# A change to a kernel

A Trainium2 kernel in raw Bass. Each change is traced through the code before it is run; then its result is given, and at the end why.

## The inputs

From the reference program:

~~~python
D_MODEL = 1024
BATCH = 1
SEQ = 512
DEPTH = 2
N_MIXERS = 2
BLOCK_Q = 128
EPS = 1e-6
FOX_HEADS = 16
FOX_HEAD_DIM = D_MODEL // FOX_HEADS
FOX_IN = 3 * D_MODEL + FOX_HEADS
FORGET_BIAS_INIT = 3.0
MLA_HEADS = 16
MLA_Q_RANK = 384
MLA_KV_RANK = 256
MLA_NOPE_DIM = 64
MLA_ROPE_DIM = 32
MLA_V_DIM = 64
MLA_QK_DIM = MLA_NOPE_DIM + MLA_ROPE_DIM
MLA_IN = MLA_Q_RANK + MLA_KV_RANK + MLA_ROPE_DIM
ROPE_THETA = 10000.0
N_GROUPS = 4
EXPERTS_PER_GROUP = 4
N_EXPERTS = N_GROUPS * EXPERTS_PER_GROUP
TOP_K_IN_GROUP = 2
D_EXPERT = 256
N_FOX_LAYERS = (DEPTH + 1) // 2
N_MLA_LAYERS = DEPTH // 2
DEPTH_2 = 1
CHUNK = 64
MIX_WIDTH = D_MODEL
CONV_WIDTH = MIX_WIDTH // 2
CONV_KSIZE = 31
RW_WIDTH = MIX_WIDTH - CONV_WIDTH
RW_HEAD_DIM = 64
RW_HEADS = RW_WIDTH // RW_HEAD_DIM
LORA_W = 64
LORA_A = 64
LORA_G = 128
RW_PROJ = 3 * RW_WIDTH + LORA_W + LORA_A + LORA_G
IN_PROJ = 2 * CONV_WIDTH + RW_PROJ
PEER_HEADS = 8
PEER_NKEYS = 128
PEER_TOPK = 16
PEER_QDIM = 256
LN_EPS = 1e-5
def setup_inputs(seed=0):
    out = dict(first_inputs(seed))
    for name, value in second_inputs(seed + 1).items():
        if name != "x":
            out[name + "_2"] = value
    return out
def setup_inputs(seed=0):
    import zlib
    import numpy as np
    out = dict(_drawn_inputs(seed))
    spreads = {}
    factors = {'b_ada': 3.082,
     'mix_norm': 7.409,
     'ffn_norm': 3.352,
     'fox_q_norm': 7.809,
     'fox_k_norm': 8.0,
     'mla_q_lat_norm': 8.0,
     'mla_kv_lat_norm': 8.0,
     'mla_q_norm': 8.0,
     'mla_k_norm': 8.0,
     'moe_b_grp': 8.0,
     'moe_b_rt': 8.0,
     'cond_b_2': 5.15,
     'conv_b_2': 8.0,
     'conv_ln_g_2': 55.103,
     'conv_ln_b_2': 200.0,
     'rw_w2_2': 38.852,
     'rw_a0_2': 8.0,
     'rw_kk_2': 61.047,
     'rw_ka_2': 35.507,
     'rw_rk_2': 4.498,
     'rw_lnx_g_2': 64.0,
     'rw_lnx_b_2': 200.0,
     'ln1_b_2': 2.804,
     'ln2_b_2': 2.781}
    for name, (base, spread) in spreads.items():
        noise = np.random.default_rng([zlib.crc32(name.encode()), seed]).standard_normal(out[name].shape)
        drawn = base * np.exp(spread * noise) if base else spread * noise
        out[name] = __import__('jax').numpy.asarray(drawn.astype(out[name].dtype))
    for name, factor in factors.items():
        out[name] = (out[name] * factor).astype(out[name].dtype)
    return out
~~~

## The kernel

This version passes the check below. Parts that the changes do not touch are left out, as marked.

~~~python
import math
from contextlib import ExitStack, contextmanager
import numpy as np
import concourse.bass as bass
from concourse import mybir
F32 = mybir.dt.float32
F32R = mybir.dt.float32r
BF16 = mybir.dt.bfloat16
I32 = mybir.dt.int32
U32 = mybir.dt.uint32
ACT = mybir.ActivationFunctionType
ALU = mybir.AluOpType
# ... lines 13 to 15 left out
TILES = SEQ // P
D = 1024
KD = D // P
BANK = 512
HALF = 256
# ... lines 21 to 24 left out
HEADS = 16
FOX_DK = D // HEADS
DV = 64
Q_RANK, KV_RANK, NOPE, ROPE = 384, 256, 64, 32
# ... lines 29 to 33 left out
class Stage:
    before = None
    def __init__(self, nc, name):
        self.nc, self.name, self.ctx, self.sem_ctx, self.sems = nc, name, ExitStack(), ExitStack(), []
    def sb(self, name, shape, dtype=F32):
        return self.ctx.enter_context(self.nc.sbuf_tensor(f"{self.name}_{name}", list(shape), dtype))
    def ps(self, name, shape, dtype=F32):
        return self.ctx.enter_context(self.nc.psum_tensor(f"{self.name}_{name}", list(shape), dtype))
# ... lines 42 to 48 left out
    def block(self):
        with self.nc.Block() as block:
            if Stage.before is not None:
# ... lines 52 to 58 left out
    def __exit__(self, *error):
        if Stage.before is not None:
            Stage.before.sem_ctx.close()
        Stage.before = self
# ... lines 63 to 68 left out
        cls.before = None
# ... lines 70 to 77 left out
def constants(nc, a, g):
    with Stage(nc, "const") as s:
        loaded = s.sem("loaded")
        with s.block() as block:
            @block.sync
            def _(sp):
                sp.dma_start(g.ident[:], a["ident"]).then_inc(loaded, 16)
# ... lines 85 to 88 left out
def modulation(nc, g, name, c_dram, w_dram, b_dram):
    CH, SLOTS = HALF_ROWS * D // BANK, 3
    with Stage(nc, name) as s:
# ... lines 92 to 95 left out
        ring = s.sb("ring", [P, SLOTS, KD, BANK])
        acc = s.ps("acc", [P, SLOTS, BANK])
# ... lines 98 to 101 left out
        with s.block() as block:
# ... lines 103 to 114 left out
            def _(act):
# ... lines 116 to 118 left out
                with act.Fori(0, CH // SLOTS) as i:
                    for u in range(SLOTS):
                        act.wait_ge(summed, SLOTS * i + u + 1)
                        nc.scalar.copy(mod[:, bass.ds((SLOTS * i + u) * BANK, BANK)], acc[:, u]).then_inc(kept, 1)
# ... lines 123 to 128 left out
            def _(pe):
                pe.wait_ge(rep, 2)
                pe.wait_ge(small, 32)
                with pe.Fori(0, CH // SLOTS) as i:
                    for u in range(SLOTS):
# ... lines 134 to 137 left out
                        nc.tensor.matmul(acc[:, u], ones[:], bias[:, bass.ds((SLOTS * i + u) * BANK, BANK)],
                                         start=False, stop=True).then_inc(summed, 1)
class SideSums:
    RING = 3
    def __init__(self, nc, s, g, w_dram, room, first, count):
        self.nc, self.g, self.w_dram = nc, g, w_dram
        self.first, self.steps = first, KD * count
# ... lines 145 to 174 left out
def normed(nc, g, name, kind, gain=None, first=None, rows_dram=None, late=None, late_bias=None):
    SHIFT, SCALE, HALVES, BANKS = 0, 1, D // BANK, 4
    with Stage(nc, name) as s:
        SLOTS = 2 if rows_dram is None else TILES
# ... lines 179 to 188 left out
        if late is not None:
            sums, bias, ones = s.sb("sums", [P, HALF_ROWS, D]), s.sb("bias", [1, HALF_ROWS, D]), s.sb("ones", [P, P])
            acc = s.ps("acc", [P, BANKS, BANK])
# ... lines 192 to 194 left out
        with s.block() as block:
            @block.sync
            def _(sp):
                if late is not None:
# ... lines 199 to 201 left out
                if gain is not None:
                    sp.dma_start(gain_row[:], gain).then_inc(loaded, 16)
                if rows_dram is not None:
# ... lines 205 to 209 left out
            def _(act):
                def keep_late(n):
                    m = late_rows[n // HALVES] * HALVES + n % HALVES
                    act.wait_ge(summed, n + 1)
                    nc.scalar.copy(g.mod[:].rearrange("p j d -> p (j d)")[:, m * BANK:(m + 1) * BANK], acc[:, n % BANKS]).then_inc(mod_kept, 1)
# ... lines 215 to 220 left out
                if late is not None:
# ... lines 222 to 225 left out
                if late is not None:
# ... lines 227 to 234 left out
            def _(dve):
                then = Chain(dve, order)
                if late is not None:
# ... lines 238 to 252 left out
                if late is not None:
                    dve.wait_ge(mod_kept, HALVES)
                if gain is not None:
# ... lines 256 to 261 left out
                for t in range(TILES):
# ... lines 263 to 271 left out
                    if late is not None and t == 0:
                        dve.wait_ge(mod_kept, 2 * HALVES)
                    nc.vector.tensor_tensor(h[:, t % SLOTS], h[:, t % SLOTS], g.mod[:, SHIFT], ALU.add).then_inc(shifted, 1)
                    if first is not None and t == 0:
# ... lines 276 to 278 left out
            def _(pe):
                if late is not None:
                    for n in range(HALF_ROWS * HALVES):
                        j, columns = late_rows[n // HALVES], slice(n % HALVES * BANK, (n % HALVES + 1) * BANK)
# ... lines 283 to 286 left out
                for t in range(TILES):
# ... lines 288 to 290 left out
                    for k in range(KD):
                        last = nc.tensor.transpose(pt[:, t % 2, k], h[:, t % SLOTS, k * P:(k + 1) * P], g.ident[:])
# ... lines 293 to 305 left out
def project_rows(nc, name, lhs, kc, w_dram, chunks, width, keep=None, gate=None, x=None, alpha=1.0, side=None):
    assert chunks % 2 == 0
    with Stage(nc, name) as s:
# ... lines 309 to 312 left out
        acc = s.ps("acc", [P, 2, TILES, BANK])
# ... lines 314 to 319 left out
        with s.block() as block:
            @block.sync
            def _(sp):
# ... lines 323 to 329 left out
                if side is None:
# ... lines 331 to 349 left out
            def _(act):
# ... lines 351 to 353 left out
                def step(n, u, i):
                    for t in range(TILES):
                        if keep is not None:
# ... lines 357 to 364 left out
                if keep is not None:
# ... lines 366 to 370 left out
            def _(dve):
# ... lines 372 to 374 left out
                def step(n, u, i):
                    for t in range(TILES):
                        if keep is None:
# ... lines 378 to 390 left out
                if keep is None:
# ... lines 392 to 394 left out
                if side is None:
# ... lines 396 to 401 left out
def turn_rows(nc, g, name, rows, chunks, turned):
    with Stage(nc, name) as s:
        pt = s.ps("pt", [P, 4, TILES, P])
        done, kept = s.sem("done"), s.sem("kept")
        with s.block() as block:
            @block.tensor
            def _(pe):
                for c in range(chunks):
                    if c >= 4:
                        pe.wait_ge(kept, c - 3)
                    for t in range(TILES):
                        last = nc.tensor.transpose(pt[:, c % 4, t], rows[:, t, c * P:(c + 1) * P], g.ident[:])
# ... lines 414 to 464 left out
def forget_gates(nc, g, name, w_dram, b_dram, scratch, cum_q, cum_k):
    with Stage(nc, name) as s:
# ... lines 467 to 473 left out
        with s.block() as block:
# ... lines 475 to 484 left out
            def _(pe):
# ... lines 486 to 490 left out
                for t in range(TILES):
                    last = nc.tensor.transpose(turned[:, t], cum[:, t * P:(t + 1) * P], g.ident[:HEADS, :HEADS])
# ... lines 493 to 497 left out
                then(nc.scalar.activation(size[:], z[:], ACT.Abs))
                then(nc.scalar.activation(small[:], size[:], ACT.Exp, scale=-1.0))
                then(nc.scalar.activation(soft[:], small[:], ACT.Ln, bias=1.0))
            @block.vector
            def _(dve):
                then = Chain(dve, order)
                then(nc.vector.memset(ones[:], 1.0))
                dve.wait_ge(loaded, 32)
                dve.wait_ge(summed, 1)
                then(nc.vector.tensor_scalar(z[:], logits[:], b[:], None, ALU.add))
                then(nc.vector.tensor_scalar(low[:], z[:], 0.0, None, ALU.min))
                dve.wait_ge(steps, 3)
                then(nc.vector.tensor_tensor(logs[:], low[:], soft[:], ALU.subtract))
                then(nc.vector.tensor_scalar(z[:], ones[:], 0.0, None, ALU.mult))
                then(nc.vector.tensor_tensor_scan(cum[:], ones[:], logs[:], 0.0, ALU.mult, ALU.add))
                dve.wait_ge(turn, 1)
                then(nc.vector.tensor_copy(cum_q[:], turned[:]))
def attention(nc, g, name, q, k, v, o, dk, side, v_step=DV, v_at=0, cum_q=None, cum_k=None):
    STEPS, LOOP = TILES * HEADS, 2 * TILES
    LOOPS = STEPS // LOOP
    AHEAD = 2
    with Stage(nc, name) as s:
        qs, ks = s.sb("qs", [P, TILES, dk]), s.sb("ks", [P, TILES, dk])
        qT, kT = s.sb("qT", [dk, 2, SEQ]), s.sb("kT", [dk, 2, SEQ])
        z, p = s.sb("z", [P, 2, SEQ]), s.sb("p", [P, 2, SEQ])
        pT = s.sb("pT", [P, 2, TILES, P])
        low, total, inv = s.sb("low", [P, 2]), s.sb("total", [P, TILES]), s.sb("inv", [P, 2])
        tq, tk = s.ps("tq", [dk, SEQ]), s.ps("tk", [dk, SEQ])
        scores, tp = s.ps("scores", [P, 2, SEQ]), s.ps("tp", [P, 2, TILES, P])
        out = s.ps("out", [P, 2, BANK])
        copied, turned, kept = s.sem("copied"), s.sem("turned"), s.sem("kept")
        scored, biased, masked, maxed = s.sem("scored"), s.sem("biased"), s.sem("masked"), s.sem("maxed")
        raised, p_turned, p_kept = s.sem("raised"), s.sem("p_turned"), s.sem("p_kept")
        started = s.sem("started")
        mixed, inverted, done = s.sem("mixed"), s.sem("inverted"), s.sem("done")
        side = side(s)
        def part(start, size):
            return slice(start, start + size) if isinstance(start, int) else bass.ds(start, size)
        def step(k, r):
            return LOOP * k + r, 2 * k + r // TILES, r // TILES % 2, r % TILES
        def slots(slot):
            for n in range(1, STEPS):
                slot((n - 1) // LOOP, (n - 1) % LOOP + 1)
        def exists(k, r):
            return not isinstance(k, int) or LOOP * k + r < STEPS
        with s.block() as block:
            @block.sync
            def _(sp):
                side.move(sp, 0, side.steps)
            @block.gpsimd
            def _(pool):
                with pool.Fori(0, HEADS) as h:
                    pool.wait_ge(turned, h + 1)
                    nc.gpsimd.tensor_copy(qs[:], q[:, :, bass.ds(h * dk, dk)]).then_inc(copied, 1)
                    nc.gpsimd.tensor_copy(ks[:], k[:, :, bass.ds(h * dk, dk)]).then_inc(copied, 1)
            @block.tensor
            def _(pe):
                def turn_head(h):
                    pe.wait_ge(copied, 2 * h + 2)
                    pe.wait_ge(kept, 2 * h + 2)
                    pe.sem_inc(started, 1)
                    for src, dst in ((qs, tq), (ks, tk)):
                        for t in range(TILES):
                            last = nc.tensor.transpose(dst[:, t * P:(t + 1) * P], src[:, t], g.ident[:])
                    last.then_inc(turned, 1)
                def score(k, r):
                    n, h, u, i = step(k, r)
                    width = (i + 1) * P
                    pe.wait_ge(kept, 2 * h + 4)
                    pe.wait_ge(biased, n + 1)
                    nc.tensor.matmul(scores[:, i % 2, :width], qT[:, u, i * P:(i + 1) * P], kT[:, u, :width],
                                     start=True, stop=True).then_inc(scored, 1)
                def turn(k, r):
                    n, h, u, i = step(k, r)
                    pe.wait_ge(raised, n + 1 + AHEAD)
                    pe.wait_ge(p_kept, n + 1)
                    for j in range(i + 1):
                        last = nc.tensor.transpose(tp[:, i % 2, j], p[:, i % 2, j * P:(j + 1) * P], g.ident[:])
                    last.then_inc(p_turned, 1)
                def mix(k, r):
# ... lines 578 to 583 stand in the diff
                    last.then_inc(mixed, 1)
                def slot(k, r):
                    if exists(k, r + 2):
                        score(k, r + 2)
                    turn(k, r)
                    mix(k, r - 1)
                    if r % TILES == 0 and exists(k, r + TILES):
                        turn_head(2 * k + r // TILES + 1)
                pe.sem_inc(turned, 1)
                pe.sem_inc(scored, 2 * TILES)
                pe.sem_inc(p_turned, AHEAD)
                pe.sem_inc(mixed, AHEAD)
                turn_head(0)
                for r in range(3):
                    score(0, r)
                turn(0, 0)
                turn_head(1)
                slots(slot)
                mix(LOOPS - 1, LOOP - 1)
            @block.scalar
            def _(act):
                def keep_head(h, u):
                    act.wait_ge(turned, h + 2)
                    act.wait_ge(scored, TILES * h + TILES)
                    nc.scalar.copy(qT[:, u], tq[:]).then_inc(kept, 1)
                    nc.scalar.copy(kT[:, u], tk[:]).then_inc(kept, 1)
                def raise_(k, r):
                    n, h, u, i = step(k, r)
                    width = (i + 1) * P
                    act.wait_ge(maxed, n + 1)
                    act.wait_ge(p_turned, n + 1)
                    act.wait_ge(done, n + 1)
                    nc.scalar.activation(p[:, i % 2, :width], z[:, i % 2, :width], ACT.Exp, bias=low[:, i % 2:i % 2 + 1],
                                         accum_out=total[:, i:i + 1]).then_inc(raised, 1)
                def keep(k, r):
                    n, h, u, i = step(k, r)
                    act.wait_ge(p_turned, n + 1 + AHEAD)
                    act.wait_ge(mixed, n + 1)
                    nc.scalar.copy(pT[:, i % 2, :i + 1], tp[:, i % 2, :i + 1]).then_inc(p_kept, 1)
                def slot(k, r):
                    if exists(k, r + 1):
                        raise_(k, r + 1)
                    keep(k, r)
                    if r % TILES == 0 and exists(k, r + TILES):
                        keep_head(2 * k + r // TILES + 1, (r // TILES + 1) % 2)
                act.sem_inc(kept, 2)
                act.sem_inc(raised, AHEAD)
                act.sem_inc(p_kept, AHEAD)
                keep_head(0, 0)
                raise_(0, 0)
                raise_(0, 1)
                keep(0, 0)
                keep_head(1, 1)
                slots(slot)
            @block.vector
            def _(dve):
                def bias(k, r):
                    n, h, u, i = step(k, r)
                    width = (i + 1) * P
                    dve.wait_ge(scored, n + 1 + 2 * TILES)
                    dve.wait_ge(raised, n + 1)
                    if cum_q is None:
                        nc.vector.tensor_copy(z[:, i % 2, :width], scores[:, i % 2, :width]).then_inc(biased, 1)
                    else:
                        nc.vector.scalar_tensor_tensor(
                            z[:, i % 2, :width], scores[:, i % 2, :width], cum_q[:, i, part(h, 1)],
                            cum_k[:, part(h, 1), :width].rearrange("p o t -> p (o t)"),
                            ALU.add, ALU.subtract).then_inc(biased, 1)
                    dve.wait_ge(biased, n + 1 + AHEAD)
                    diagonal = z[:, i % 2, i * P:width]
                    nc.vector.tensor_tensor(diagonal, diagonal, g.causal[:], ALU.add).then_inc(masked, 1)
                    dve.wait_ge(masked, n + 1)
                    nc.vector.tensor_reduce(low[:, i % 2:i % 2 + 1], z[:, i % 2, :width], AX, ALU.max,
                                            negate=True).then_inc(maxed, 1)
                def divide(k, r):
                    n, h, u, i = step(k, r)
                    dve.wait_ge(mixed, n + 1 + AHEAD)
                    nc.vector.reciprocal(inv[:, i % 2:i % 2 + 1], total[:, i:i + 1]).then_inc(inverted, 1)
                    dve.wait_ge(inverted, n + 1)
                    nc.vector.tensor_scalar(o[:, i, part(h * DV, DV)], out[:, i % 2, :DV], inv[:, i % 2:i % 2 + 1],
                                            None, ALU.mult).then_inc(done, 1)
                def slot(k, r):
                    if exists(k, r + 2):
                        bias(k, r + 2)
                    divide(k, r - 1)
                    n = LOOP * k + r
                    for m in range(side.steps * (n - 1) // (STEPS - 1), side.steps * n // (STEPS - 1)):
                        side.add(dve, m)
                dve.sem_inc(biased, AHEAD)
# ... lines 673 to 681 left out
        earlier, number = s.sb("earlier", [P, P]), s.sb("number", [P, TILES])
# ... lines 683 to 695 left out
        more, upto, before = s.sb("more", [P, GROUPS]), s.sb("upto", [P, GROUPS]), s.sb("before", [P, GROUPS])
# ... lines 697 to 841 left out
def landing(g, rising, extra=None):
    places = [g.hT[:, 2 * m:2 * m + 2].rearrange("p a (b n) -> p (a b) n", n=P) for m in range(4)]
    if extra is not None:
# ... lines 845 to 855 left out
def expert_blocks(nc, g, name, layer, at, raw, w_in, early, rows_dram, out_dram, gate_up, down, gate_row):
    STEPS, BLOCKS_, HALVES, FK = TOKEN_BLOCKS * PER_GROUP, TOKEN_BLOCKS, D // BANK, D_EXPERT // P
    FIXED = GROUPS * PER_GROUP
    assert FIXED % DN_SLOTS == 0 and STEPS % DN_SLOTS == 0
    with Stage(nc, name) as s:
        s.adopt(w_in, early)
        gu_hi, gu_lo = s.sb("gu_hi", [P, 2, KD, BANK], F32R), s.sb("gu_lo", [P, 2, KD, BANK], F32R)
# ... lines 863 to 869 left out
        risen = s.ps("risen", [P, 2, BANK])
        flipped = s.ps("flipped", [P, 2, BANK])
        low = s.ps("low", [P, HALVES, BANK])
# ... lines 873 to 891 left out
        with s.block() as block:
# ... lines 893 to 949 left out
            def _(pe):
                def turn_rows_of(b):
# ... lines 952 to 954 left out
                    for k in range(KD):
                        last = nc.tensor.transpose(turned[:, k], rows[:, b % 2, k * P:(k + 1) * P], g.ident[:])
# ... lines 957 to 968 left out
                def turn_bent(n):
# ... lines 970 to 972 left out
                    for f in range(FK):
                        last = nc.tensor.transpose(flipped[:, n % 2, f * P:(f + 1) * P], bent[:, n % 2, f * P:(f + 1) * P], g.ident[:])
                    last.then_inc(bent_turned, 1)
                def lower(n):
# ... lines 977 to 984 left out
                    for half in range(HALVES):
                        for f in range(FK):
                            last = nc.tensor.matmul(low[:, half], bent_t[:, n % 2, f], dn_slot(n)[:, f, half * BANK:(half + 1) * BANK],
# ... lines 988 to 1037 left out
            def _(dve):
# ... lines 1039 to 1052 left out
                def gate(b):
# ... lines 1054 to 1056 left out
                    for half in range(HALVES):
                        columns = slice(half * BANK, (half + 1) * BANK)
# ... lines 1059 to 1075 left out
def split_latents(nc, g, name, kv, rope_rows, pos_dram, freq_dram, k, cos, sin):
    HALF = ROPE // 2
# ... lines 1078 to 1080 left out
    with Stage(nc, name) as s:
        pos_i, pos = s.sb("pos_i", [P, TILES], I32), s.sb("pos", [P, TILES])
        freq = s.sb("freq", [P, HALF])
        angle, turns, size = (s.sb(x, [P, TILES, HALF]) for x in ("angle", "turns", "size"))
# ... lines 1085 to 1087 left out
        with s.block() as block:
# ... lines 1089 to 1097 left out
            def _(dve):
# ... lines 1099 to 1102 left out
                then(v.tensor_tensor(angle[:], pos[:].unsqueeze(2).to_broadcast([P, TILES, HALF]),
                                     freq[:].unsqueeze(1).to_broadcast([P, TILES, HALF]), ALU.mult))
# ... lines 1105 to 1120 left out
def rotate(nc, name, rows, cos, sin):
    HALF = ROPE // 2
    with Stage(nc, name) as s:
        parts = s.sb("parts", [P, 2, 4, HEADS, HALF])
        times, turned = s.sem("times"), s.sem("turned")
        jobs = [(r, t) for r in rows for t in range(TILES)]
        with s.block() as block:
            @block.vector
            def _(dve):
                v = nc.vector
                for n, (r, t) in enumerate(jobs):
                    heads = r[:, t].rearrange("p (h d) -> p h d", h=HEADS)
                    x1, x2 = heads[:, :, NOPE:NOPE + HALF], heads[:, :, NOPE + HALF:]
                    c, d = (y[:, t].unsqueeze(1).to_broadcast([P, HEADS, HALF]) for y in (cos, sin))
# ... lines 1135 to 1152 left out
def turn_cols(nc, g, name, cols, chunks, keeps):
    with Stage(nc, name) as s:
        pt = s.ps("pt", [P, 2, chunks, P])
        done, kept = s.sem("done"), s.sem("kept")
        with s.block() as block:
            @block.tensor
            def _(pe):
                for t in range(TILES):
                    if t >= 2:
                        pe.wait_ge(kept, t - 1)
                    for c in range(chunks):
                        last = nc.tensor.transpose(pt[:, t % 2, c], cols[:, c, t * P:(t + 1) * P], g.ident[:])
# ... lines 1165 to 1170 left out
def hybrid_in(nc, g, name, w_in_dram, conv_w, conv_b, pT, out, side):
    PAD, CONV_CHUNKS, SLOTS = TAPS - 1, 2 * CC, 2
    with Stage(nc, name) as s:
# ... lines 1174 to 1177 left out
        acc = s.ps("acc", [P, SLOTS, BANK])
# ... lines 1179 to 1382 left out
def rwkv(nc, g, name, a, o, y):
# ... lines 1384 to 1406 left out
    with Stage(nc, f"{name}_solve") as s:
# ... lines 1408 to 1412 left out
        pair, mid = s.ps("pair", [P, 2, BANK]), s.ps("mid", [P, 2, BANK])
# ... lines 1414 to 1418 left out
        with s.block() as block:
# ... lines 1420 to 1450 left out
            def _(pe):
# ... lines 1452 to 1460 left out
                def mix(m):
# ... lines 1462 to 1469 left out
                    nc.tensor.matmul(mid[feats[m], m % 2, HALF:], rows["kappa"][:, t, cols[m]], value_in[:, m % 2],
# ... lines 1471 to 1485 left out
            def _(act):
                for m, (t, c, h) in enumerate(units):
# ... lines 1488 to 1490 left out
                    nc.scalar.copy(new[c][feats[m], spans_of[m]], mid[feats[m], m % 2, HALF:].rearrange("p (n v) -> p n v", n=BLOCKS)).then_inc(kept, 1)
# ... lines 1492 to 1522 left out
    with Stage(nc, f"{name}_spans") as s:
# ... lines 1524 to 1526 left out
        mid, out = s.ps("mid", [P, 2, BANK]), s.ps("out", [P, 2, BANK])
# ... lines 1528 to 1531 left out
        with s.block() as block:
# ... lines 1533 to 1582 left out
            def _(dve):
# ... lines 1584 to 1592 left out
                for m, (t, c, h) in enumerate(units):
# ... lines 1594 to 1601 left out
                    v.tensor_tensor(step[feats[m], c, spans_of[m]], state[feats[m], m % 2, 0],
                                    g.ident[feats[m], feats[m]].unsqueeze(1).to_broadcast([RW_DIM, BLOCKS, RW_DIM]), ALU.add).then_inc(step_kept, 1)
# ... lines 1604 to 1613 left out
    with Stage(nc, f"{name}_state") as s:
        heads = s.sb("heads", [P, 2])
        acc = s.ps("acc", [P, 2, 2, RC, RW_DIM])
        rest = s.ps("rest", [P, 2, BANK])
# ... lines 1618 to 1743 left out
def peer_scores(nc, name, hi, lo, w_dram, keys_dram, value, at):
    LISTS = 2 * PEER_HEADS
    with Stage(nc, name) as s:
# ... lines 1747 to 1751 left out
        made, scores = s.ps("made", [P, 2, BANK]), s.ps("scores", [P, 2, TILES, KEYS])
# ... lines 1753 to 1827 left out
def peer_mix(nc, g, name, hi, lo, rows, value, at, w_dram, z_dram, x_dram, a, acc_rows):
    CHUNKS, HALVES, T, STORES = KEYS, D // BANK, TILES - 1, 3
    PIECES, GROUPS_, KEPT = 13, P // GROUP, 3 * HOME
    BANK_TOKENS = BANK // KEYS
    with Stage(nc, name) as s:
# ... lines 1833 to 1852 left out
        both = s.sb("both", [P, PEER_HEADS, WIDE])
# ... lines 1854 to 1863 left out
        low, risen = s.ps("low", [P, T, HALVES, BANK]), s.ps("risen", [P, 2, BANK])
# ... lines 1865 to 1907 left out
        with s.block() as block:
# ... lines 1909 to 1983 left out
            def _(pe):
                up = lambda w, n, k: w[:, n % 3, k * P:(k + 1) * P]
                def turn(j):
                    pe.wait_ge(picked, j + 1)
                    for part, taken in enumerate((flat(found[:, 0]), flat(found[:, 1]), gates[:, 1])):
                        last = nc.tensor.transpose(low[:, 2, j % 2, part * P:(part + 1) * P], taken, g.ident[:])
# ... lines 1990 to 1999 left out
                for n in range(CHUNKS):
# ... lines 2001 to 2007 left out
                    if turn_at(n) is not None:
                        turn(turn_at(n))
                    if group_at(n) is not None:
# ... lines 2011 to 2013 left out
                for m in range(CHUNKS):
# ... lines 2015 to 2017 left out
                    for t in range(T):
                        for half in range(HALVES):
                            columns = slice(half * BANK, (half + 1) * BANK)
# ... lines 2021 to 2024 left out
            def _(act):
# ... lines 2026 to 2060 left out
                for n in range(CHUNKS):
# ... lines 2062 to 2068 left out
                    if turn_at(n) is not None:
                        keep_turned(turn_at(n))
                    if group_at(n) is not None:
# ... lines 2072 to 2081 left out
            def _(dve):
# ... lines 2083 to 2186 left out
                for n in range(CHUNKS):
                    split(n + 2)
                    for c in dots_at[n - 2]:
                        add(c)
                    group = group_at(n + 1)
                    if group is not None:
                        make_rows(group)
                    for p in pieces_at(n):
                        piece(p)
                    for c in dots_at[n]:
                        dot(c)
                make(0)
                make(1)
                cut(0)
                make(2)
                cut(1)
                for m in range(CHUNKS + 2):
                    if m + 2 < CHUNKS:
                        cut(m + 2)
                        split(CHUNKS + m + 2)
                        if m + 3 < CHUNKS:
                            make(m + 3)
                    for c in dots_at[CHUNKS + m - 2]:
                        add(c)
                    for c in dots_at[CHUNKS + m]:
                        dot(c)
                dve.wait_ge(added, PICKS + 1)
                dve.wait_ge(x_back, 16)
                v.tensor_tensor(acc_rows, acc_rows, g.mod[:, 2], ALU.mult).then_inc(gated, 1)
                dve.wait_ge(gated, 1)
                v.scalar_tensor_tensor(g.x[:, 0], g.x[:, 0], ALPHA, acc_rows, ALU.mult, ALU.add).then_inc(done, 1)
                dve.wait_ge(lowered, CHUNKS)
                for t in range(T):
                    part = got[:, t, :D]
                    v.tensor_tensor(part, low[:, t].rearrange("p a n -> p (a n)"), g.mod[:, 2], ALU.mult).then_inc(gated, 1)
                    dve.wait_ge(gated, t + 2)
                    v.scalar_tensor_tensor(g.x[:, t + 1], g.x[:, t + 1], ALPHA, part, ALU.mult, ALU.add).then_inc(done, 1)
def peer(nc, g, name, a, rows, sum_rows):
    with ExitStack() as own:
        hi, lo = (own.enter_context(nc.sbuf_tensor(f"{name}_h_{x}", [P, KD, SEQ], F32R)) for x in ("hi", "lo"))
        z_dram, w_dram = (nc.dram_tensor(f"{name}_{x}", [KEYS, P, DENSE], F32, kind="Internal").ap() for x in ("z", "w"))
        x_dram = nc.dram_tensor(f"{name}_x", [P, TILES, D], F32, kind="Internal").ap()
        split_rows(nc, g, f"{name}_split", hi, lo)
        lists = [P, TILES, 2 * PEER_HEADS, TOP]
        with nc.sbuf_tensor(f"{name}_value", lists, F32) as value, nc.sbuf_tensor(f"{name}_at", lists, U32) as at:
            peer_scores(nc, f"{name}_scores", hi, lo, a["peer_wq"], a["peer_keys"], value, at)
            peer_mix(nc, g, f"{name}_mix", hi, lo, rows, value, at, w_dram, z_dram, x_dram, a, sum_rows)
def build_program(nc, a, out):
    with ExitStack() as own:
        def sb(name, shape, dtype=F32):
            return own.enter_context(nc.sbuf_tensor(name, shape, dtype))
        g = Global()
        g.x = sb("x", [P, TILES, D])
        g.hT = sb("hT", [P, KD, SEQ])
        g.mod = sb("mod", [P, HALF_ROWS, D])
        g.ident, g.causal, g.iota = sb("ident", [P, P]), sb("causal", [P, P]), sb("iota", [P, P])
        g.c_act = sb("c_act", [P, 2, KD])
        g.gu_got, g.dn_got, g.rows_in, g.fetched = ([own.enter_context(nc.semaphore(f"{x}{u}")) for u in range(n)] for x, n in (
            ("gu_got", GU_SLOTS), ("dn_got", DN_SLOTS), ("rows_in", 2), ("fetched", TILES)))
        constants(nc, a, g)
        g.side_sums = nc.dram_tensor("side_sums", [LATE_ROWS, P, D], F32, kind="Internal").ap()
        bias = a["side_b"]
        modulation(nc, g, "ada0", a["c_both"], a["w_ada0"], a["b_ada"])
        normed(nc, g, "fox_norm", "rms", a["mix_gain"][0])
        fox(nc, g, a)
        moe(nc, g, a, 0, late=0, late_bias=bias)
        normed(nc, g, "mla_norm", "rms", a["mix_gain"][1], late=3, late_bias=bias)
        mla(nc, g, a)
        moe(nc, g, a, 1, late=6, late_bias=bias)
        normed(nc, g, "hybrid_norm", "ln", late=9, late_bias=bias)
        hybrid(nc, g, a)
        layer_norm_rows(nc, g, "ln1", a["ln1_g"], a["ln1_b"])
        with nc.sbuf_tensor("peer_rows", [P, D], F32) as rows, nc.sbuf_tensor("peer_sum_rows", [P, D], F32) as sum_rows:
            normed(nc, g, "peer_norm", "ln", first=rows[:], late=12, late_bias=bias)
            peer(nc, g, "peer", a, rows[:], sum_rows[:])
        layer_norm_rows(nc, g, "ln2", a["ln2_g"], a["ln2_b"])
        with Stage(nc, "store") as s:
            stored = s.sem("stored")
            with s.block() as block:
                @block.sync
                def _(sp):
                    sp.dma_start(out.rearrange("o (t p) d -> p (o t) d", p=P), g.x[:]).then_inc(stored, 16)
                    sp.wait_ge(stored, 16)
# ... lines 2270 to 2275 stand in the diff
    with nc.sbuf_tensor("fox_o", [P, TILES, D], F32) as o:
        with ExitStack() as own:
            qkv = own.enter_context(nc.sbuf_tensor("fox_qkv", [P, TILES, 3 * D], F32))
            q, k, v = (qkv[:, :, j * D:(j + 1) * D] for j in range(3))
            project_rows(nc, "fox_in", g.hT, KD, a["fox_w_in"], 3 * D // HALF, HALF, keep=qkv, side=lambda s: SideSums(nc, s, g, a["side_w"], o, 0, 5))
            cum_q = own.enter_context(nc.sbuf_tensor("fox_cum_q", [P, TILES, HEADS], F32))
            cum_k = own.enter_context(nc.sbuf_tensor("fox_cum_k", [P, HEADS, SEQ], F32))
            sums = nc.dram_tensor("fox_sums", [HEADS, SEQ], F32, kind="Internal").ap()
            forget_gates(nc, g, "fox_gates", a["fox_w_f"], a["fox_b_f"], sums, cum_q, cum_k)
            head_norms(nc, "fox_heads", [(q, a["fox_q_norm"], FOX_DK ** -0.5), (k, a["fox_k_norm"], 1.0)], FOX_DK)
            attention(nc, g, "fox_attn", q, k, v, o, FOX_DK, lambda s: SideSums(nc, s, g, a["side_w"], hidden_room(g), 6, 2), cum_q=cum_q, cum_k=cum_k)
        turn_rows(nc, g, "fox_turn", o, KD, g.hT)
        project_rows(nc, "fox_out", g.hT, KD, a["fox_w_out"], D // HALF, HALF, gate=g.mod[:, 2], x=g.x, side=lambda s: SideSums(nc, s, g, a["side_w"], o, 5, 1))
def mla(nc, g, a):
    def sides(room, first, count):
        return lambda s: SideSums(nc, s, g, a["side_w"], room, first, count)
    kq, kkv = Q_RANK // P, KV_RANK // P
    with nc.sbuf_tensor("mla_low", [P, TILES, Q_RANK + KV_RANK + ROPE], F32) as low, nc.sbuf_tensor("mla_o", [P, TILES, HEADS * DV], F32) as o:
        project_rows(nc, "mla_in", g.hT, KD, a["mla_w_in"], 2, (Q_RANK + KV_RANK + ROPE) // 2, keep=low, side=sides(o, 8, 1))
        head_norms(nc, "mla_q_lat", [(low[:, :, :Q_RANK], a["mla_q_lat"], 1.0)], Q_RANK, heads=1)
        head_norms(nc, "mla_kv_lat", [(low[:, :, Q_RANK:Q_RANK + KV_RANK], a["mla_kv_lat"], 1.0)], KV_RANK, heads=1)
        turn_rows(nc, g, "mla_turn_low", low, kq + kkv, g.hT)
        with ExitStack() as own:
            def sb(name, shape):
                return own.enter_context(nc.sbuf_tensor(f"mla_{name}", shape, F32))
            q, k, kv = sb("q", [P, TILES, HEADS * QK]), sb("k", [P, TILES, HEADS * QK]), sb("kv", [P, TILES, HEADS * (NOPE + DV)])
            cos, sin = sb("cos", [P, TILES, ROPE // 2]), sb("sin", [P, TILES, ROPE // 2])
            project_rows(nc, "mla_uq", g.hT[:, :kq], kq, a["mla_w_uq"], 4, HEADS * QK // 4, keep=q)
            project_rows(nc, "mla_ukv", g.hT[:, kq:kq + kkv], kkv, a["mla_w_ukv"], 4, BANK, keep=kv)
            split_latents(nc, g, "mla_split", kv, low[:, :, Q_RANK + KV_RANK:], a["positions"], a["freq"], k, cos, sin)
            head_norms(nc, "mla_heads", [(q, a["mla_q_norm"], QK ** -0.5), (k, a["mla_k_norm"], 1.0)], QK)
            rotate(nc, "mla_rotate", (q, k), cos, sin)
            attention(nc, g, "mla_attn", q, k, kv, o, QK, sides(hidden_room(g), 9, 2), v_step=NOPE + DV, v_at=NOPE)
        turn_rows(nc, g, "mla_turn", o, KD, g.hT)
        project_rows(nc, "mla_out", g.hT, KD, a["mla_w_out"], D // HALF, HALF, gate=g.mod[:, 2], x=g.x, side=sides(o, 11, 1))
def moe(nc, g, a, layer, late, late_bias):
    name = f"moe{layer}"
    rows_dram = nc.dram_tensor(f"{name}_rows", [SEQ, D], F32, kind="Internal").ap()
    out_dram = nc.dram_tensor(f"{name}_out", [TOKEN_BLOCKS * P, D], F32, kind="Internal").ap()
    gate_up, down = a[f"moe_gate_up{layer}"], a[f"moe_down{layer}"]
    with ExitStack() as own:
        raw = own.enter_context(nc.sbuf_tensor(f"{name}_raw", [P, GU_SLOTS, KD, BANK], F32))
        early = ExitStack()
        w_in = [early.enter_context(nc.semaphore(f"{name}_w_in{u}")) for u in range(GU_SLOTS)]
        at = Global()
        at.token = own.enter_context(nc.sbuf_tensor(f"{name}_token", [P, TOKEN_BLOCKS], U32))
        at.weight = own.enter_context(nc.sbuf_tensor(f"{name}_weight", [P, TOKEN_BLOCKS, PER_GROUP], F32))
        at.place = own.enter_context(nc.sbuf_tensor(f"{name}_place", [P, TILES], U32))
        at.row = own.enter_context(nc.sbuf_tensor(f"{name}_row", [P, TOKEN_BLOCKS - GROUPS, PER_GROUP], U32))
        expert_fetch(nc, f"{name}_fetch", raw, w_in, gate_up)
        normed(nc, g, f"moe_norm{layer}", "rms", a["ffn_gain"][layer], rows_dram=rows_dram, late=late, late_bias=late_bias)
        route(nc, g, f"moe_route{layer}", a["moe_w_route"][layer], a["moe_b_route"][layer], a["earlier"], a["number"], at)
        expert_blocks(nc, g, f"{name}_blocks", layer, at, raw, w_in, early, rows_dram, out_dram, gate_up, down, g.mod[:, 2])
def hybrid(nc, g, a):
    with nc.sbuf_tensor("hybrid_y", [P, TILES, D], F32) as y:
        with ExitStack() as own:
            o = Global()
            o.alpha, o.beta, o.kappa, o.rho, o.grown, o.value = (
                own.enter_context(nc.sbuf_tensor(f"rw_{x}", [P, RC, SEQ], F32))
                for x in ("alpha", "beta", "kappa", "rho", "grown", "value"))
            o.gate = own.enter_context(nc.sbuf_tensor("rw_gate", [P, TILES, RW], F32))
            o.bonus = own.enter_context(nc.sbuf_tensor("rw_bonus", [P, TILES, RW_HEADS], F32))
            with nc.sbuf_tensor("hybrid_pT", [P, IN_CHUNKS, SEQ], F32) as pT:
                with nc.sbuf_tensor("conv_cols", [P, CC, SEQ], F32) as conv:
                    hybrid_in(nc, g, "hybrid_in", a["w_in"], a["conv_w"], a["conv_b"], pT, conv,
                              lambda s: SideSums(nc, s, g, a["side_w"], y, 12, 3))
                    with nc.sbuf_tensor("conv_rows", [P, TILES, CONV], F32) as conv_rows:
                        turn_cols(nc, g, "conv_turn", conv, CC, [conv_rows[:, t].rearrange("p (c n) -> p c n", n=P) for t in range(TILES)])
                        conv_norm(nc, g, "conv_norm", conv_rows, a["conv_gain"], a["conv_shift"], y)
                rwkv_inputs(nc, g, "rw_in", a, pT, o)
            rwkv(nc, g, "rw", a, o, y)
        turn_rows(nc, g, "hybrid_turn", y, KD, g.hT)
        project_rows(nc, "hybrid_out", g.hT, KD, a["w_out"], D // HALF, HALF, gate=g.mod[:, 2], x=g.x, alpha=ALPHA)
def row_chunks(w, width):
    k, n = w.shape
    return w.reshape(k // P, P, n // width, width).transpose(2, 1, 0, 3)
def side_rows(w):
    return w.reshape(KD, P, -1, D).transpose(2, 0, 1, 3).reshape(-1, P, D)
def in_columns(v):
    return v.reshape(-1, P).T
def everywhere(v):
    return np.broadcast_to(v[..., None, :], v.shape[:-1] + (P, v.shape[-1]))
def shape_constants():
    i = np.arange(P)
    same = i[:, None] // SPAN == i[None] // SPAN
    before, upto = i[:, None] < i[None], i[:, None] <= i[None]
    half = ROPE // 2
    return {
        "ident": np.eye(P),
# ... lines 2365 to 2375 left out
def laid_out(x):
# ... lines 2377 to 2381 left out
    return {
# ... lines 2383 to 2385 left out
        "w_ada0": row_chunks(x["w_ada"][0][:, :HALF_ROWS * D], BANK), "b_ada": x["b_ada"][0:1, :HALF_ROWS * D],
# ... lines 2387 to 2389 left out
        "fox_w_in": row_chunks(fox_w[:, :3 * D], HALF),
# ... lines 2391 to 2393 left out
        "fox_w_out": row_chunks(x["fox_w_out"][0], HALF),
        "mla_w_in": row_chunks(x["mla_w_in"][0], (Q_RANK + KV_RANK + ROPE) // 2),
        "mla_q_lat": everywhere(x["mla_q_lat_norm"][0]), "mla_kv_lat": everywhere(x["mla_kv_lat_norm"][0]),
        "mla_w_uq": row_chunks(x["mla_w_uq"][0], HEADS * QK // 4), "mla_w_ukv": row_chunks(x["mla_w_ukv"][0], BANK),
        "mla_q_norm": everywhere(x["mla_q_norm"][0]), "mla_k_norm": everywhere(x["mla_k_norm"][0]),
        "mla_w_out": row_chunks(x["mla_w_out"][0], HALF),
# ... lines 2400 to 2408 left out
        "w_out": row_chunks(x["w_out_2"], HALF),
# ... lines 2410 to 2428 left out
~~~

## The check

Each version is built for the chip and then run in the instruction-level simulator with its race detector on. The run must end, and the outputs must be finite and agree with the reference within bounds. A version can fail by a data race, a semaphore race, a deadlock, NaN or inf, wrong values, a read of memory that it has not written, or a refusal by the build. The simulator fills memory that was never written with NaN and refuses most reads of bytes that still belong to an earlier tile. The race detector takes semaphore waits and drains, with what follows from them, as order. Queue order serves between TensorE's matmuls and transposes, except in the row-tile case below; on another engine it does not order a compute instruction's write after an earlier compute instruction's read, whatever the distance. It also counts as data races, when nothing orders them, two engines on one PSUM bank and 32-partition quadrant, reads included; two matmuls from different row tiles of one tiling mode into one bank and quadrant; and two Pool instructions in which different Q7 cores both read or both write the same 16 partitions, the cores being counted from each operand's start partition. A wait on an engine's compute instruction covers its earlier compute instructions. Most reads of SBUF or PSUM bytes last written under another tensor's name are refused, padding included.

## Change 1, to the kernel above

~~~diff
--- before.py
+++ after.py
@@ -578,6 +578,8 @@
                     n, h, u, i = step(k, r)
                     pe.wait_ge(p_kept, n + 1 + AHEAD)
                     pe.wait_ge(done, n + 1 + TILES - AHEAD)
+                    if cum_q is not None and r % 2 == 0:
+                        nc.tensor.matmul(out[:, i % 2, :HALF], g.ident[:], g.x[:, i, :HALF], start=True, stop=True)
                     for j in range(i + 1):
                         last = nc.tensor.matmul(out[:, i % 2, :DV], pT[:, i % 2, j], v[:, j, part(h * v_step + v_at, DV)],
                                                 start=(j == 0), stop=(j == i))
@@ -2270,6 +2272,9 @@
         Stage.finish(nc)
 class Global:
     pass
+def idle_products(nc, g, out, count):
+    for n in range(count):
+        nc.tensor.matmul(out, g.ident[:], g.x[:, n % TILES, :BANK], start=True, stop=True)
 def hidden_room(g):
     return g.hT.rearrange("p (a b) n -> p a (b n)", a=SideSums.RING + 1)
 def fox(nc, g, a):
~~~

### Trace

1. The diff, hunk by hunk.
- Hunk 1, `mix` in `attention`: when `cum_q is not None and r % 2 == 0`, one TensorE matmul is added, with `g.ident[:]` times `g.x[:, i, :HALF]` into PSUM `out[:, i % 2, :HALF]`, `start=True, stop=True`. It has no increment and no wait of its own.
- Hunk 2: a new function `idle_products`, which emits matmuls into a given `out`.

2. Hunk 2. No printed line calls `idle_products`, and the diff adds no call. It emits nothing. `BANK` and `TILES` are module names.

3. Which trips get the new matmul? Only `fox_attn` passes `cum_q`; `mla_attn` is unchanged. TILES = 4, LOOP = 8, STEPS = 64. `slots` is a Python loop, so `r` is an int. It gives r = 1..8 to `slot`, which calls `mix(k, r - 1)` with r - 1 = 0..7; the tail is `mix(7, 7)`. Inside `mix`, i = r % 4, so even r gives i = 0 or 2, and i % 2 = 0.
- n = 0: i = 0. n = 2: i = 2. n = 34 (k = 4, r = 2): i = 2. n = 62: i = 2. n = 63: odd, no extra matmul.
All 32 extra matmuls write `out[:, 0, 0:256]`.

4. Are the operands legal? `out` is `[P, 2, BANK]` fp32, so slot 0 is one whole 2 KiB bank, and 256 columns are 1 KiB of it. The stationary operand is `[128, 128]` fp32 in SBUF, the moving one `[128, 256]` fp32 in SBUF, K = 128 on both, start partition 0. N = 256 is under the 512 limit. Index i ≤ 2 lies within `g.x` of shape `[P, 4, 1024]`. No memory or semaphore is allocated.

5. Does the write collide with the VectorE read of the same bank? `divide` reads `out[:, i % 2, :DV]` in the `tensor_scalar` that ends `.then_inc(done, 1)`. The Trainium skill, "PSUM — Partial Sum Buffer", states that two engines on one bank and quadrant collide even on disjoint columns, so the whole bank counts. The new matmul stands after `pe.wait_ge(done, n + 1 + TILES - AHEAD)`, that is done ≥ n + 3.
The seed of `done` is in the lines left out after `dve.sem_inc(biased, AHEAD)`. The printed lines bound it: `mix(0)` waits for done ≥ 3 before any divide can run, and `raise_` waits for done ≥ n + 1 before rewriting `total[:, i]`, last read by divide n − 4, which fits a seed of 4 = TILES. With 4, divide m leaves done = m + 5, so n + 3 means divide n − 2 has finished. That is the last reader of bank 0: n = 2 waits for 5 (divide 0), n = 62 for 65 (divide 60). Whatever the seed, the j = 0 matmul writes this bank behind the identical wait with no instruction in between, and the added matmul inherits that wait.

6. The next read of the bank. `divide(n)` waits `mixed ≥ n + 1 + AHEAD`; with the seed of 2, `last.then_inc(mixed, 1)` of mix n brings it to n + 3. The Trainium skill, "TensorE: Matmul & The Clock Gate", states that matmuls start and end in program order, so the increment on the last one covers the added one before it. Divide n − 1 may run alongside, but it reads slot 1, another bank. `last` is still assigned only in the j loop, so `mixed` counts are as before.

7. Are the values disturbed? The added matmul writes x[:, i, 0:256] into columns 0..255 and sets their written-bits. Then j = 0 has `start=True`: it clears the bits over the bank on all four quadrants and overwrites columns 0..63. For i = 2, j = 1 and 2 add onto those columns, whose bits j = 0 has set. For i = 0 the group is a single matmul. Columns 64..255 keep x data that `divide` never reads. The added matmul comes before the group and not inside it, so no partial sum loses its bits. Both writes use the full 128 rows, one row tile, where queue order serves.

8. Who wrote `g.x` and `g.ident`? `g.ident` is loaded in `constants` and read by the transposes of this same stage. The load of `g.x` is in left-out lines; it is the residual stream, allocated in `build_program` under the name `x` for the whole program, and normed by `fox_norm` several stages earlier. Its values are finite inputs, and times the identity they stay finite.

9. Does anything write `g.x` during `fox_attn`? The side sums use `hidden_room(g)`, a view of `g.hT`; `divide` writes `o`. The next printed writer is `project_rows(... "fox_out" ..., x=g.x)`, two stages later. The last extra read, at n = 62, is covered by `mixed` through `divide(62)` and `done`, and `fox_turn` consumes `o` after that. The stage boundary code is left out.

10. Weighing. No semaphore count moves, no space grows, and the extra product is overwritten where it is read. The riskiest new access is the write to bank 0 of `out` against the read in `divide(n − 2)`, closed by `pe.wait_ge(done, n + 1 + TILES - AHEAD)`. The version is expected to pass.

Verdict before the run: it passes the check (chance of passing: 93 in 100).

### Result

The version passed the check. It also gave the right result on a Trainium2 chip.

## Why change 1 passed

A near version failed with a data race:

~~~text
PsumBankConflict: PSUM bank conflict (core 0): DVE READ(fox_attn_out) and the earlier PE WRITE(fox_attn_out) both use PSUM bank 7, partitions 0-31, and nothing orders them: the earlier instruction is PE instruction #1281 and engine DVE is only synchronized with PE instructions through #1280.
Prior Instruction I-1548 :  PE Matmult out=[dt.float32@fox_attn_out_set+768:[[1024, 128], [1, 256]]] in=[dt.float32@x_set+2048:[[4096, 128], [1, 256]], dt.float32@ident_set:[[128, 128], [1, 128]]] start_tensor_calc=True stop_tensor_calc=True tile_size=(128, 128) tile_position=(0, 0) 
[cut]
~~~

From that version to this one:

~~~diff
--- before.py
+++ after.py
@@ -579,4 +579,6 @@
                     pe.wait_ge(p_kept, n + 1 + AHEAD)
                     pe.wait_ge(done, n + 1 + TILES - AHEAD)
+                    if cum_q is not None and r % 2 == 0:
+                        nc.tensor.matmul(out[:, i % 2, :HALF], g.ident[:], g.x[:, i, :HALF], start=True, stop=True)
                     for j in range(i + 1):
                         last = nc.tensor.matmul(out[:, i % 2, :DV], pT[:, i % 2, j], v[:, j, part(h * v_step + v_at, DV)],
@@ -588,6 +590,4 @@
                     turn(k, r)
                     mix(k, r - 1)
-                    if cum_q is not None and r % 2 == 0:
-                        nc.tensor.matmul(out[:, (r - 1) % 2, HALF:], g.ident[:], g.x[:, r % TILES, :HALF], start=True, stop=True)
                     if r % TILES == 0 and exists(k, r + TILES):
                         turn_head(2 * k + r // TILES + 1)
~~~

The weak point is the TensorE write into a bank of `out` that `divide` reads. The Trainium skill, "PSUM — Partial Sum Buffer", counts two engines on one bank and quadrant as a collision even on disjoint columns, so the write must be fenced on both sides. Before it stands `pe.wait_ge(done, n + 1 + TILES - AHEAD)`. After it stands `last.then_inc(mixed, 1)`, on a later matmul; by the check's rule a wait on an engine's compute instruction covers its earlier compute instructions, so `dve.wait_ge(mixed, n + 1 + AHEAD)` covers the added write. The j = 0 matmul with `start=(j == 0)` overwrites the 64 columns that are read.

The near version put the write after `mix(k, r - 1)`, into `out[:, (r - 1) % 2, HALF:]`: with r even, slot 1, the bank just mixed. The message agrees: offset 768 is 512 + 256, and `x_set+2048` is tile 2, so r % 4 = 2. That write follows the matmul that increments `mixed`, hence "only synchronized with PE instructions through #1280" while the write is #1281. The reader is the `tensor_scalar` in `divide`, the only printed VectorE read of `out`, likely divide 1. It reads columns 0..63 and the write covers 256..511; the bank alone decides. The near version on a chip: not run.

The trace in hindsight. Steps 5 and 6 decided it together: the `done` wait orders the write after divide n − 2, and the increment of `mixed` on a later matmul orders it before divide n. Step 10 ranked the first as the riskiest, while the near version broke on the second, which step 6 had closed. Step 5 inferred the seed of `done` (4), which stands in left-out lines, from the printed waits; steps 8 and 9 rested on the unprinted load of `g.x`, on unprinted stages not writing it, and on the unprinted stage boundary. The pass settles that none of these gave a race or an unwritten read, and that the build accepts the fp32 operands of step 4.

To carry over. When a matmul without an increment of its own is added into a PSUM bank and quadrant that another engine reads, check both sides: with no drain or barrier to order it, it must come after the wait for that bank's previous reader and before the matmul whose increment releases the next reader, even if its columns are never read.
